# A change to a kernel

A Trainium2 kernel in raw Bass. Each change is traced through the code before it is run; then its result is given, and at the end why.

## The inputs

From the reference program:

~~~python
D_MODEL = 1024
BATCH = 1
SEQ = 1024
DEPTH = 1
DEC_BATCH = 8
DEC_SEQ = 1
PAST_LEN = 2048
PAGE_SIZE = 128
NSA_HEADS = 8
NSA_KV_HEADS = 2
NSA_GROUP = NSA_HEADS // NSA_KV_HEADS
HEAD_DIM = 64
ROPE_DIM = HEAD_DIM // 4
ROPE_THETA = 500000.0
CMP_BLOCK = 32
CMP_STRIDE = 16
SEL_BLOCK = 64
SEL_TOPN = 16
WINDOW = 512
Q_BLOCK = 128
FORCE_BONUS = 1000.0
N_NSA_ROWS = 4
DN_HEADS = 4
DN_HEAD_DIM = 128
DN_WIDTH = DN_HEADS * DN_HEAD_DIM
DN_CONV = 4
DN_CHUNK = 64
N_GROUPS = 4
EXPERTS_PER_GROUP = 8
N_EXPERTS = N_GROUPS * EXPERTS_PER_GROUP
TOP_K = 2
D_EXPERT = 512
MOE_BLOCK = 128
EPS = 1e-6
NSA_Q_COLS = NSA_HEADS * HEAD_DIM
NSA_KV_COLS = NSA_KV_HEADS * HEAD_DIM
SPLIT_SIZES = (NSA_Q_COLS,) + (NSA_KV_COLS,) * 6 + (NSA_HEADS * 3, 3 * DN_WIDTH, DN_HEADS, DN_HEADS, DN_WIDTH, D_MODEL, D_MODEL)
IN_COLS = sum(SPLIT_SIZES)
kernel_name = 'hybrid_nsa_gdn_hmoe_step'
~~~

The reference program's inputs, by name, type and shape:

~~~text
x_prompt: float32 [1, 1024, 1024]
x_sample: float32 [8, 1, 1024]
cache_nsa: float32 [1, 160, 128, 4, 2, 64]
page_table: int32 [8, 16]
state_win: float32 [1, 8, 512, 2, 2, 64]
state_dn_conv: float32 [1, 8, 3, 1536]
state_dn_S: float32 [1, 8, 4, 128, 128]
norm_mix: float32 [1, 1024]
w_in: float32 [1, 1024, 5408]
q_norm: float32 [1, 64]
k_norm: float32 [1, 3, 64]
cmp_pos: float32 [1, 2, 32, 64]
w_cmp: float32 [1, 2, 32, 64, 64]
dn_conv_w: float32 [1, 4, 1536]
dn_A_log: float32 [1, 4]
dn_dt_bias: float32 [1, 4]
dn_norm: float32 [1, 128]
w_proj_a: float32 [1, 512, 1024]
w_proj_b: float32 [1, 512, 1024]
w_out: float32 [1, 1024, 1024]
norm_ffn: float32 [1, 1024]
w_router_g: float32 [1, 1024, 4]
b_router_g: float32 [1, 4]
w_router_e: float32 [1, 1024, 32]
b_router_e: float32 [1, 32]
w_gate: float32 [1, 32, 1024, 512]
w_up: float32 [1, 32, 1024, 512]
w_down: float32 [1, 32, 512, 1024]
~~~

## The kernel

This version passes the check below. Parts that the changes do not touch are left out, as marked.

~~~python
from contextlib import ExitStack
import numpy as np
import concourse.bass as bass
from concourse import mybir
BF16 = mybir.dt.bfloat16
F32 = mybir.dt.float32
I32 = mybir.dt.int32
ALU = mybir.AluOpType
ACT = mybir.ActivationFunctionType
AX = mybir.AxisListType
P = 128
D = 1024
KD = D // P
TP = 1024
TS = 8
TT = TP + TS
NT = TP // P
# ... lines 18 to 21 left out
NH, NKV, HD = 8, 2, 64
ROT = 8
DH, DD = 4, 128
DW = DH * DD
NE, NG, EPG = 32, 4, 8
# ... lines 27 to 34 left out
MAXBLK = 53
# ... lines 36 to 39 left out
RAB, RZ, RW = 1304, 1312, 1824
def constants():
    cols, where, at = [], {}, 0
# ... lines 43 to 89 left out
CONST, WHERE = constants()
# ... lines 91 to 95 left out
    def at(self, name, offset, shape, dt=F32):
        self.n += 1
        return self.nc.alloc_sbuf_tensor_at(f"{name}_{self.n}", shape, dt, offset=offset)
# ... lines 99 to 110 left out
class Region:
    def __init__(self, L, start, end):
        self.L, self.start, self.end = L, start, end
    def __call__(self, name, shape, dt=F32):
        size = int(np.prod(shape[1:])) * (2 if dt == mybir.dt.bfloat16 else 4)
        r = self.L.at(name, self.start, shape, dt)
        self.start += (size + 31) // 32 * 32
        assert self.start <= self.end, (name, self.start, self.end)
        return r
BASE = 16512
A_HT = BASE
A_CONST = A_HT + KD * TT * 4
A_OB = A_CONST + ((CONST.shape[1] * 4 + 31) // 32) * 32
A_R = A_OB + DH * TT * 4
A_RS = A_R + NT * RW * 4
A_DN = A_RS + RW * 4
A_OA = A_DN + 12 * TT * 4
A_FREE = A_OA + DH * TT * 4
A_QT = A_DN
A_KT = A_QT + 4 * TT * 4
# ... lines 131 to 137 stand in the diff
class Steps:
    def __init__(self, engine, semaphore):
        self.engine, self.semaphore, self.n = engine, semaphore, 0
    def __call__(self, ins):
        self.n += 1
        ins.then_inc(self.semaphore, 1)
        self.engine.wait_ge(self.semaphore, self.n)
def block_project(nc, L, PS, C, constants_in, table, x_p, x_s, norm_gain, w_in, hT, R, Rs, dnT, state_conv, conv_w, A_log, dt_bias, q_norm, k_norm, state_win, ab_p, ab_s,
                  out_conv_p, out_conv_s, kv_p, kv_s, win_p, win_s):
    NC = 12
    NR = 4 + 3 * TS
    ctx = ExitStack()
    with ctx:
# ... lines 151 to 155 left out
        par_loaded, gain_loaded, act_step, dve_step, qsq_done, qss_done, mean_done, r_done, gain_ready, x_done, xg_done, rope_done, stored = map(
            sem, ("par_loaded", "gain_loaded", "act_step", "dve_step", "qsq", "qss", "mean", "r", "gain", "x", "xg", "rope", "stored"))
        x_loaded = [sem(f"x_loaded{i}") for i in range(4)]
# ... lines 159 to 161 left out
        N = Region(L, A_DN, A_OA)
        x4, junk, xn, rms, rs, ng = (N(n, [P] + d) for n, d in (("x", [4, D]), ("junk", [D]), ("xn", [2, D]), ("rms", [16]), ("rs", [16]), ("norm_gain", [KD])))
        sizes = [P] * NT + [TS]
        HEAD = WHERE["ones"][0]
        w = [L.at("w0", A_OB, [P, KD, 512]), L.at("w1", A_OA, [P, KD, 512])]
        wv = w_in.rearrange("(k p) n -> p k n", p=P)
        F = Region(L, A_FREE, A_END - 512)
# ... lines 169 to 173 left out
        gain = F("q_gain", [P, 3, HD])
# ... lines 175 to 179 left out
        tail = L.at("conv_tail", A_RS, [P, NC * P])[32:43, :]
# ... lines 181 to 184 left out
        for c, (pieces, at) in enumerate(loads):
            width = sum(b - a for a, b in pieces)
            first.append(len(units))
            if at is not None:
                for t in (range(NT + 1) if c < 6 else (NT, *range(NT))):
                    n = P if t < NT else TS
                    dst = R[:, t, at:at + width] if t < NT else Rs[0:TS, at:at + width]
                    if at == 0:
                        dst = dst.rearrange("p (j g d) -> p g j d", g=NKV, d=HD)
                    units.append((c, n, width, None, t, dst))
# ... lines 195 to 205 left out
        Z = 6
# ... lines 207 to 212 left out
        norm_at = {first[Z] + 3 + k: range(4 * k, 4 * k + 4) for k in range(6)}
# ... lines 214 to 219 left out
        def _(sp):
# ... lines 221 to 227 left out
            def tile(t):
                if t >= 4:
                    sp.wait_ge(xn_ready, t - 3)
                src = x_p[0, t * P:(t + 1) * P, :] if t < NT else x_s[:, 0, :]
                sp.dma_start(x4[0:sizes[t], t % 4, :], src).then_inc(x_loaded[t % 4], 16)
# ... lines 233 to 244 left out
            sp.dma_start(gain[:, 0, :], q_norm.unsqueeze(0).to_broadcast([P, HD])).then_inc(gain_loaded, 16)
            sp.dma_start(gain[:, 1, :], k_norm[0].unsqueeze(0).to_broadcast([P, HD])).then_inc(gain_loaded, 16)
            sp.dma_start(gain[:, 2, :], k_norm[1].unsqueeze(0).to_broadcast([P, HD])).then_inc(gain_loaded, 16)
# ... lines 248 to 261 left out
        def _(pe):
# ... lines 263 to 296 left out
            def turn(t):
# ... lines 298 to 301 left out
                for k in range(KD):
# ... lines 303 to 317 left out
            for i, (c, m_rows, n, m, t, _) in enumerate(units):
# ... lines 319 to 325 left out
                for k in range(KD):
# ... lines 327 to 334 left out
                    ins = nc.tensor.matmul(PS[i % 4][0:m_rows, 0:n], lhsT, rhs, start=(k == 0), stop=(k == KD - 1))
# ... lines 336 to 351 left out
        def _(act):
# ... lines 353 to 364 left out
            def square(t):
                n = sizes[t]
                act.wait_ge(x_loaded[t % 4], 16 * (t // 4 + 1))
# ... lines 368 to 372 left out
            for i, (c, m_rows, n, m, t, dst) in enumerate(units):
                act.wait_ge(mm_done, i + 1)
                s = PS[i % 4][0:m_rows, 0:n]
                if i in sample_units:
                    s, dst = PS[i % 4][:, 0:n], parts[:, 0:n]
# ... lines 378 to 381 left out
                nc.scalar.copy(dst, s).then_inc(act_copied, 1)
# ... lines 383 to 400 left out
        def _(pool):
            pool.wait_ge(head_loaded, 16)
            for t, n in enumerate(sizes):
                pool.wait_ge(squares_done, t + 1)
                pool.tensor_scalar(rms[0:n, t:t + 1], rms[0:n, t:t + 1], 1.0 / D, EPS, ALU.mult, ALU.add).then_inc(msq_done, 1)
# ... lines 406 to 421 left out
            for c, n, x in cases:
                pool.wait_ge(x_done, c + 1)
                for i, (at, h, slot) in enumerate(GROUPS):
                    ins = nc.gpsimd.tensor_tensor(heads(x, at, h), heads(x, at, h), gain[0:n, i:i + 1, :].to_broadcast([n, h, HD]), ALU.mult)
# ... lines 426 to 433 left out
        def _(dve):
# ... lines 435 to 532 left out
            nc.vector.tensor_scalar(gain[:, 0, :], gain[:, 0, :], HD ** -0.5, None, ALU.mult).then_inc(gain_ready, 1)
# ... lines 534 to 551 left out
def block_delta(nc, L, PS, C, dnT, ab, S_out):
    ctx = ExitStack()
    with ctx:
# ... lines 555 to 564 left out
        t, u = Region(L, A_OA, A_END - 512), Region(L, A_OB, A_R)
# ... lines 566 to 568 left out
        Wb, Bf, X = (t(n, C4) for n in ("W", "B_first", "X"))
# ... lines 570 to 901 left out
def block_delta_sample(nc, L, PS, C, state_S, dnT, ab_s, Os, S_out):
    ctx = ExitStack()
    with ctx:
# ... lines 905 to 909 left out
        t = Region(L, A_OA, A_OS)
# ... lines 911 to 988 left out
def block_gate_compress(nc, L, PS, C, dnT, Os, R, Rs, dn_norm, obT, gates_p, gates_s, qT, kT, cmp_pos, w_cmp, cpos, kv_cmp):
    ctx = ExitStack()
    with ctx:
        sem = L.signals.named("h_")
        gain_loaded, silu_done, zg_done, sq_done, ss_done, mean_done, r_done, y_done, y_tp_done, ob_copied, dve_step = map(
            sem, ("gain", "silu", "zg", "sq", "ss", "mean", "r", "y", "y_tp", "ob_copied", "dve_step"))
# ... lines 995 to 998 left out
        T = Region(L, A_FREE, A_OS)
        sq, y, gain = T("h_sq", [P, 2, DH, P]), T("h_y", [P, 2, DH, P]), T("h_gain", [P, P])
# ... lines 1001 to 1009 left out
        def _(sp):
# ... lines 1011 to 1016 left out
            sp.dma_start(gain[:, :], dn_norm.unsqueeze(0).to_broadcast([P, P])).then_inc(gain_loaded, 16)
# ... lines 1018 to 1032 left out
        def _(pool):
# ... lines 1034 to 1041 left out
            for c, n, o, z in tiles:
                pool.wait_ge(silu_done, c + 1)
                nc.gpsimd.tensor_tensor(z, z, gain[0:n, :].unsqueeze(1).to_broadcast([n, DH, P]), ALU.mult).then_inc(zg_done, 1)
# ... lines 1045 to 1131 left out
def load_pair_weights(nc, engine, w_cmp, W, loaded):
    for i in range(2):
        for t in range(2):
            for a in range(2):
                engine.dma_start(W[64 * t:64 * t + 64, i, :, a, :],
                                 w_cmp[i, 16 * a:16 * a + 16].rearrange("(q t) d e -> t d q e", t=2)[t]).then_inc(loaded, 16)
def block_cmp_norm(nc, L, PS, C, k_gain, n, B, kc, kcT, base, end, bank=0, values=None):
    ctx = ExitStack()
    with ctx:
        sem = L.signals.named(f"r{B}_")
        loaded, mean_done, r_done, k_ready, tp_done, copied, dve_step = map(sem, ("loaded", "mean", "r", "k_ready", "tp", "copied", "dve_step"))
        T = Region(L, base, end)
        gain = T("r_gain", [P, HD])
# ... lines 1145 to 1150 left out
        def _(sp):
            sp.dma_start(gain[:, :], k_gain.unsqueeze(0).to_broadcast([P, HD])).then_inc(loaded, 16)
# ... lines 1153 to 1163 left out
        def _(dve):
# ... lines 1165 to 1171 left out
            step(nc.vector.tensor_tensor(x, x, gain[0:n, :].unsqueeze(1).to_broadcast([n, 2 * B, HD]), ALU.mult))
# ... lines 1173 to 1191 left out
def block_attend_prompt(nc, L, PS, C, qT, kT, kcT, kv_cmp, R, gates, oaT):
# ... lines 1193 to 1195 left out
    with ctx:
# ... lines 1197 to 1199 left out
        T = Region(L, A_MID - 2 * TT * 4, A_OA)
        T2 = Region(L, A_FREE, A_SMALL)
# ... lines 1202 to 1229 left out
        def at(i, branch, k):
            return (CMP, SEL + k * P, WINB + (k - window(i)) * P)[branch]
# ... lines 1232 to 1255 left out
        def _(pe):
            def score(u, k):
# ... lines 1258 to 1260 left out
                for piece in seg[k]:
# ... lines 1262 to 1264 left out
                    for part in piece:
# ... lines 1266 to 1347 left out
        def _(dve):
            step = Steps(dve, dve_step)
            def maxima(u, k):
# ... lines 1351 to 1354 left out
                for piece in seg[k]:
                    dve.wait_ge(s_done, n + 1)
                    for part in piece:
# ... lines 1358 to 1421 left out
        def _(act):
            def exps(u, k):
# ... lines 1424 to 1430 left out
                for piece in seg[k]:
                    job = 3 * u + max((3, 1, 2)[part[0]] for part in piece)
# ... lines 1433 to 1435 left out
                    for part in piece:
# ... lines 1437 to 1453 left out
def load_keys(queue, cache, pages, stage, key_loaded, s):
    for p in range(HP):
        n = HP * s + p
        page = queue.value_load(pages[0:1, n:n + 1], min_val=0, max_val=cache.shape[0] - 1)
        queue.dma_start(stage[s % 3][:, p], cache[bass.ds(page, 1), :, 0:3 * P].rearrange("a t (i c) -> (a t) i c", c=P)).then_inc(key_loaded[s % 3], 16)
class Values:
    def __init__(self, nc, L, cache, pages):
# ... lines 1461 to 1464 left out
        self.tail = L.at("v_tail", A_SMALL - 1024, [P, 2, P])
        self.stage = [L.at(f"v_stage{i}", A_DN + 12288 * i, [P, n, P]) for i, n in enumerate((14, 24, 24))]
        self.pairs = L.at("v_pairs", A_R + 8192, [P, 32, P])
        self.weights = L.at("v_weights", A_R, [P, 16, P])
        homes = ((self.early, 0), (self.pairs, 16), (self.weights, 48), (self.tail, 64), (self.stage[1], 66), (self.stage[2], 90), (self.stage[0], 114))
        self.home = {first + i: tile[:, i, :] for tile, first in homes for i in range(tile.shape[1])}
    def load(self, queue, loaded, first, end):
        for n in range(first, end):
            page = queue.value_load(self.pages[0:1, n:n + 1], min_val=0, max_val=self.cache.shape[0] - 1)
            queue.dma_start(self.home[n], self.cache[bass.ds(page, 1), :, 3 * P:4 * P].rearrange("a t c -> (a t) c")).then_inc(loaded[n // 64], 16)
def block_window_keys(nc, L, PS, C, state_win, page_table, qT, kT, gates_s, qbd, snew, g64, pages, sw, cache, stage, key_loaded):
    ctx = ExitStack()
    with ctx:
# ... lines 1478 to 1480 left out
        kw = L.at("w_k", A_R, [P, TS, WIN // P, P])
        kwT = L.at("w_kT", A_R + 16384, [P, TS, WIN])
# ... lines 1483 to 1534 left out
def block_cache_keys(nc, L, PS, C, cache, pages, w_cmp, cpos, qbd, kcs, vcs, stage, key_loaded, values):
    ctx = ExitStack()
    with ctx:
# ... lines 1538 to 1540 left out
        X_ = Region(L, A_R, A_RS)
        W = X_("k_w", [P, 2, 8, 2, 64])
        T2 = [X_(f"k_T2{i}", [P, 2, 2, 8, P]) for i in range(2)]
        T3 = [X_(f"k_T3{i}", [P, PAST]) for i in range(2)]
        Y = Region(L, A_DN + 36864, A_OA - 2080)
# ... lines 1546 to 1589 left out
        def _(act):
            load_pair_weights(nc, act, w_cmp, W, w_loaded)
# ... lines 1592 to 1611 left out
        def _(pe):
# ... lines 1613 to 1623 left out
            def compress(b, c):
# ... lines 1625 to 1633 left out
                for q in range(8):
                    ins = nc.tensor.matmul(PS[6][:, c * P:(c + 1) * P], W[:, i, q, :, :].rearrange("p a e -> p (a e)"), T2[b % 2][:, i, g, q, :],
# ... lines 1636 to 1667 left out
def load_gate_weights(queue, w_in, q, wg, g_loaded):
    wv = w_in.rearrange("(k p) n -> p k n", p=P)
    for i, at in enumerate((MA0, MB0)):
        queue.dma_start(wg[q % 3][:, :, i, :], wv[:, :, at + 256 * q:at + 256 * q + 256]).then_inc(g_loaded[q % 3], 16)
def block_attend_sample(nc, L, PS, C, values, state_win, kcsT, vcs, qbd, snew, g64, sw, Rs, oaT, w_in, wg, g_loaded, w_a, wa, wa_loaded):
    ctx = ExitStack()
    with ctx:
# ... lines 1675 to 1680 left out
        X = Region(L, A_R + 40960, A_R + 49152)
        ss = L.at("b_ss", A_R + 49152, [64, PAST + 1])
        PT = L.at("b_PT", A_DN + 7168, [P, NPAGE, 64])
        wT = L.at("b_wT", A_DN + 11264, [P, WIN // P, 64])
        vw = L.at("b_vw", A_R + 24576, [P, TS, WIN // P, P])
# ... lines 1686 to 1692 left out
        def _(sp):
# ... lines 1694 to 1698 left out
            load_gate_weights(sp, w_in, 0, wg, g_loaded)
# ... lines 1700 to 1812 left out
def block_merge(nc, L, PS, C, w_in, w_b, w_out, hT, oaT, obT, mixed, wg, g_loaded, wa, wa_loaded, wo, wo_loaded):
    ctx = ExitStack()
    with ctx:
        sem = L.signals.named("x_")
        wb_loaded, mm_done, sig_done, t_done, m_done = map(sem, ("wb_loaded", "mm", "sig", "t", "m"))
        wb = L.at("x_wb", A_DN, [P, 4, D])
        T = Region(L, A_R + 32768, A_R + 41856)
        sg = [T(f"x_sig{i}", [P, 2, 512]) for i in range(2)]
        units = [(m, t0, n) for m in range(KD) for t0, n in THIRDS]
        block = ctx.enter_context(nc.Block())
        @block.sync
        def _(sp):
            sp.dma_start(wb[:, :, :], w_b.rearrange("(j p) n -> p j n", p=P)).then_inc(wb_loaded, 16)
            for q in range(1, 4):
                if q >= 3:
                    sp.wait_ge(mm_done, 6 * (q - 2))
                load_gate_weights(sp, w_in, q, wg, g_loaded)
            for i in range(2):
                sp.wait_ge(mm_done, 6 * (i + 2))
                sp.dma_start(wo[i][:, :, :], w_out[512 * i:512 * i + 512].rearrange("(k p) n -> p k n", p=P)).then_inc(wo_loaded, 16)
        @block.tensor
        def _(pe):
            for u, (m, t0, n) in enumerate(units):
# ... lines 1836 to 1841 left out
                for i in range(2):
                    for k in range(KD):
                        ins = nc.tensor.matmul(PS[b + i][:, 0:n], wg[q % 3][:, k, i, c:c + P], hT[:, k, t0:t0 + n], start=(k == 0), stop=(k == KD - 1))
# ... lines 1845 to 1857 left out
                    nc.scalar.activation(sg[u % 2][:, i, 0:n], PS[4 * (u % 2) + i][:, 0:n], ACT.Sigmoid).then_inc(sig_done, 1)
        @block.vector
        def _(dve):
            for u, (m, t0, n) in enumerate(units):
                for i in range(2):
                    dve.wait_ge(sig_done, 2 * u + i + 1)
                    nc.vector.tensor_tensor(sg[u % 2][:, i, 0:n], sg[u % 2][:, i, 0:n], PS[4 * (u % 2) + 2 + i][:, 0:n], ALU.mult).then_inc(t_done, 1)
        @block.gpsimd
        def _(pool):
# ... lines 1867 to 1873 stand in the diff
        small_loaded, scaled, zeroed, zero_stored, mm_done, x1_done, sq_done, mean_done, r_done, xn_done, h2_done, tp_done, x1T_done, lg_done, lg_copied, summed = map(
            sem, ("small", "scaled", "zeroed", "zero_stored", "mm", "x1", "sq", "mean", "r", "xn", "h2", "tp", "x1T", "lg", "lg_copied", "summed"))
        x_loaded = [sem("x_loaded0"), sem("x_loaded1")]
        h2_stored = [sem("h2_stored0"), sem("h2_stored1")]
        x1_stored = [sem(f"x1_stored{i}") for i in range(3)]
        Y = Region(L, A_HT, A_CONST)
        x = Y("o_x", [P, 2, D])
        junk = Y("o_junk", [P, D])
# ... lines 1882 to 1895 stand in the diff
        def store(sp, t):
            n = tiles[t][1]
            sp.wait_ge(h2_done, t + 1)
            sp.dma_start(h2_rows[t * P:t * P + n, :], h2p[0:n, t % 2, :]).then_inc(h2_stored[t % 2], 16)
        @block.sync
        def _(sp):
            for t, n in tiles:
                if t >= 2:
                    sp.wait_ge(x1_done, t - 1)
                src = x_p[0, t * P:(t + 1) * P, :] if t < NT else x_s[:, 0, :]
                sp.dma_start(x[0:n, t % 2, :], src).then_inc(x_loaded[t % 2], 16)
                if t == 0:
                    sp.dma_start(gain[:, :], norm_ffn.unsqueeze(0).to_broadcast([P, D])).then_inc(small_loaded, 16)
                    sp.dma_start(gk[:, :], norm_ffn.rearrange("(k p) -> p k", p=P), allow_slow_non_contiguous=True).then_inc(small_loaded, 16)
                    sp.dma_start(wr[:, :, 0:NG], w_rg.rearrange("(k p) n -> p k n", p=P)).then_inc(small_loaded, 16)
                    sp.dma_start(wr[:, :, NG:NG + NE], w_re.rearrange("(k p) n -> p k n", p=P)).then_inc(small_loaded, 16)
                    sp.dma_start(bias[:, 0:NG], b_rg.unsqueeze(0).to_broadcast([P, NG])).then_inc(small_loaded, 16)
# ... lines 1913 to 1918 stand in the diff
            sp.wait_ge(zeroed, 1)
            sp.dma_start(h2_rows[TT:TT + 1, :], zrow[:, :]).then_inc(zero_stored, 16)
            sp.wait_ge(zero_stored, 16)
        @block.tensor
        def _(pe):
            def project(t, n):
                if t >= 2:
                    pe.wait_ge(x1_done, t - 1)
                for half in range(2):
                    for k in range(KD):
                        ins = nc.tensor.matmul(PS[2 * (t % 2) + half][0:n, :], mixed[k][:, t * P:t * P + n], wo[k // 4][:, k % 4, 512 * half:512 * half + 512], start=(k == 0), stop=(k == KD - 1))
                ins.then_inc(mm_done, 1)
            pe.wait_ge(wo_loaded, 32)
            project(0, P)
            for t, n in tiles:
# ... lines 1934 to 1938 left out
                for k in range(KD):
                    ins = nc.tensor.transpose(PS[4 + k // 4][:, (k % 4) * P:(k % 4) * P + n], x1[0:n, t % 3, k * P:(k + 1) * P], C["ident"][0:n, 0:n])
# ... lines 1941 to 1946 left out
                for k in range(KD):
                    ins = nc.tensor.matmul(PS[6 + t % 2][0:n, 0:NG + NE], x1T[:, t % 2, k, 0:n], wr[:, k, :], start=(k == 0), stop=(k == KD - 1))
                ins.then_inc(lg_done, 1)
        @block.vector
        def _(dve):
            nc.vector.memset(zrow[:, :], 0.0).then_inc(zeroed, 1)
            nc.vector.memset(logits[:, NT, :], 0.0).then_inc(zeroed, 1)
            dve.wait_ge(zeroed, 2)
            def copy_logits(t, n):
                dve.wait_ge(lg_done, t + 1)
                nc.vector.scalar_tensor_tensor(logits[0:n, t, :], PS[6 + t % 2][0:n, 0:NG + NE], r[0:n, t:t + 1], bias[0:n, :], ALU.mult, ALU.add).then_inc(lg_copied, 1)
            dve.wait_ge(small_loaded, 96)
            nc.vector.tensor_tensor(wr[:, :, :], wr[:, :, :], gk[:, :].unsqueeze(2).to_broadcast([P, KD, NG + NE]), ALU.mult).then_inc(scaled, 1)
            for t, n in tiles:
                dve.wait_ge(mm_done, t + 1)
                dve.wait_ge(x_loaded[t % 2], 16 * (t // 2 + 1))
# ... lines 1963 to 1966 left out
                for half in range(2):
                    s = slice(512 * half, 512 * half + 512)
                    ins = nc.vector.tensor_tensor(x1[0:n, t % 3, s], PS[2 * (t % 2) + half][0:n, :], x[0:n, t % 2, s], ALU.add)
# ... lines 1970 to 1973 left out
                nc.vector.tensor_scalar(h2[0:n, t % 2, :], x1[0:n, t % 3, :], r[0:n, t:t + 1], None, ALU.mult).then_inc(xn_done, 1)
# ... lines 1975 to 1978 left out
        def _(act):
            for t, n in tiles:
# ... lines 1981 to 1983 left out
                nc.scalar.activation(junk[0:n, :], x1[0:n, t % 3, :], ACT.Square, accum_out=ss[0:n, t:t + 1]).then_inc(sq_done, 1)
                act.dma_start(y_p[t * P:(t + 1) * P, :] if t < NT else y_s, x1[0:n, t % 3, :]).then_inc(x1_stored[t % 3], 16)
# ... lines 1986 to 1992 left out
                act.wait_ge(s, 16 * 3)
        @block.gpsimd
        def _(pool):
            pool.wait_ge(small_loaded, 96)
            for t, n in tiles:
                pool.wait_ge(sq_done, t + 1)
                nc.gpsimd.tensor_scalar(mean[0:n, t:t + 1], ss[0:n, t:t + 1], 1.0 / D, EPS, ALU.mult, ALU.add).then_inc(mean_done, 1)
                pool.wait_ge(mean_done, t + 1)
                nc.gpsimd.tensor_tensor(r[0:n, t:t + 1], mean[0:n, t:t + 1], C["mhalf"][0:n, 0:1], ALU.pow).then_inc(r_done, 1)
# ... lines 2002 to 2022 stand in the diff
    ctx = ExitStack()
    with ctx:
# ... lines 2025 to 2031 stand in the diff
        mx, gi, den = N("mx", 1), N("gi", 1), N("den", 1)
        ga, gb = N("ga", NG), N("gb", NG)
        le, tmp, tmp2 = N("le", NE), N("tmp", NE), N("tmp2", NE)
        oh = [N("oh1", NE), N("oh2", NE)]
        m1, m2, ei = N("m1", 1), N("m2", 1), N("ei", 1)
        A = N("A", NE)
        before = Y("t_before", [P, NT1 + 1, NE])
        ex, w1 = N("ex", 1), N("w1", 1)
        count, over, end, end2, shift, eid128 = (Y("t_" + s, [P, NE]) for s in ("count", "over", "end", "end2", "shift", "eid128"))
# ... lines 2041 to 2045 left out
        Z = Region(L, A_OB + 4096, A_R)
        hot, eq, val = Z("t_hot", [P, 2 * NT1, SLOTS]), Z("t_eq", [P, 2 * NT1, MAXBLK]), Y("t_val", [P, 2 * NT1, 2, MAXBLK])
# ... lines 2048 to 2051 left out
        def _(dve):
# ... lines 2053 to 2125 left out
                ins.then_inc(hot_ready, 1)
            step(V.tensor_tensor(eb[:, :, :], cur[:, :].unsqueeze(1).to_broadcast([P, MAXOVER, NE]), C["blkid"][:, 0:MAXOVER].unsqueeze(2).to_broadcast([P, MAXOVER, NE]), ALU.is_le))
            step(V.tensor_reduce(ebs[:, :], eb[:, :, :], AX.X, ALU.add))
            V.tensor_scalar(blocks[0:1, NE:NE + MAXOVER], ebs[0:1, :], float(NE - 1), None, ALU.min)
            V.tensor_scalar(blocks[0:1, MAXBLK:MAXBLK + 1], cur[0:1, NE - 1:NE], float(NE), None, ALU.add)
            dve.wait_ge(table_done, 1)
            slot = slice(0, SLOTS)
            V.tensor_scalar(tokens[slot, 0:MAXBLK, 0], PS[3][slot, 0:MAXBLK], float(TT), None, ALU.add)
            step(V.tensor_scalar(far[slot, :], PS[3][slot, 0:MAXBLK], float(-TS), 4096.0, ALU.is_lt, ALU.mult))
            V.scalar_tensor_tensor(tokens[slot, 0:MAXBLK, 1], PS[3][slot, 0:MAXBLK], float(TS), far[slot, :], ALU.add, ALU.add)
# ... lines 2136 to 2144 stand in the diff
            nc.scalar.copy(iota[:, :], PS[2][:, 0:SLOTS]).then_inc(iota_ready, 1)
            act.wait_ge(exp_in, 1)
            nc.scalar.activation(ga[:, :, :], ga[:, :, :], ACT.Exp).then_inc(exp_done, 1)
            act.wait_ge(exp_in, 2)
            nc.scalar.activation(ex[:, :, :], ex[:, :, :], ACT.Exp).then_inc(exp_done, 1)
            act.wait_ge(weights_copied, 1)
            for j in range(3):
                nc.scalar.copy(slot_weight[SLOTS:P, :, j], slot_weight[32 * j:32 * j + 32, :, j])
        @block.tensor
        def _(pe):
# ... lines 2155 to 2157 left out
            nc.tensor.matmul(PS[0][:, 0:NE * NT1], C["strictT"], cols(A[:, :, :]), start=True, stop=False)
            nc.tensor.matmul(PS[0][:, 0:NE * NT1], C["ones"], cols(before[:, 0:NT1, :]), start=False, stop=True)
            nc.tensor.matmul(PS[1][:, 0:NE], C["ones"], before[:, NT1, :], start=True, stop=True).then_inc(rank_done, 1)
            for i in range(2 * NT1):
                n = P if i < 2 * NT else TS
                if i % (2 * NT1 // PARTS) == 0:
                    pe.wait_ge(hot_ready, i // (2 * NT1 // PARTS) + 1)
                ins = nc.tensor.matmul(PS[3][0:SLOTS, 0:2 * MAXBLK], hot[0:n, i, :], val[0:n, i, :, :].rearrange("p c b -> p (c b)"), start=(i == 0), stop=(i == 2 * NT1 - 1))
            ins.then_inc(table_done, 1)
def block_experts(nc, L, PS, C, weights, h2_rows, tokens, slot_weight, blocks, y_p, y_s):
# ... lines 2168 to 2174 stand in the diff
        T = Region(L, A_HT, A_CONST)
        x = [T(f"f_x{i}", [P, D]) for i in range(2)]
        xT = [T(f"f_xT{i}", [P, KD, SLOTS]) for i in range(2)]
        sg, a = T("f_sg", [P, 3, P]), T("f_a", [P, 3, P])
        aT = T("f_aT", [P, 3, P])
        out = [T(f"f_out{i}", [P, D]) for i in range(2)]
        gidx, sidx = (T(f"f_idx{i}", [P, 2, 2], I32) for i in range(2))
        NQ = 3 * P
        row = [slice(32 * t, 32 * t + 32) for t in range(4)]
        slot = slice(0, SLOTS)
        block = ctx.enter_context(nc.Block())
        def further(engine, each):
            n = engine.value_load(blocks[0:1, MAXBLK:MAXBLK + 1], min_val=NE, max_val=MAXBLK)
            with ExitStack() as open_tests:
                for b in range(NE, MAXBLK):
                    open_tests.enter_context(engine.If(n > b))
                    each(b)
        @block.sync
# ... lines 2193 to 2199 stand in the diff
                load(b, b % 3, b)
            def each(b):
                load(b, b % 3, sp.value_load(blocks[0:1, b:b + 1], min_val=0, max_val=NE - 1))
            further(sp, each)
        @block.gpsimd
        def _(pool):
            def gather(b):
                pool.indirect_dma_start(out=x[b % 2][slot, :], out_offset=None, in_=h2_rows,
                                        in_offset=bass.IndirectOffsetOnAxis(ap=tokens[slot, b, 0:1], axis=0),
                                        bounds_check=TT if b < 2 else TT - 1, oob_is_err=False).then_inc(x_loaded[b % 2], 16)
            def scatter(b):
                pool.wait_ge(out_act, b + 1)
                pool.wait_ge(out_dve, b + 1)
                if b >= 1:
                    pool.wait_ge(stored[1 - b % 2], 32 * ((b - 1) // 2 + 1))
                for c, y in enumerate((y_p, y_s)):
                    pool.indirect_dma_start(out=y, out_offset=bass.IndirectOffsetOnAxis(ap=tokens[slot, b, c:c + 1], axis=0), in_=out[b % 2][slot, :], in_offset=None,
                                            bounds_check=y.shape[0] - 1, oob_is_err=False, compute_op=ALU.add).then_inc(stored[b % 2], 16)
            gather(0)
            gather(1)
# ... lines 2220 to 2227 stand in the diff
            pool.wait_ge(x_loaded[1], 16 * (NE // 2 + 1))
            def each(b):
# ... lines 2230 to 2237 stand in the diff
            def transpose_rows(b, par, count):
                pe.wait_ge(x_loaded[par], 16 * count)
                if b >= 1:
                    pe.wait_ge(xT_act, b)
                    pe.wait_ge(xT_dve, b)
                for k in range(KD):
                    ins = nc.tensor.transpose(PS[k // 4][:, (k % 4) * SLOTS:(k % 4 + 1) * SLOTS], x[par][slot, k * P:(k + 1) * P], C["ident"][slot, slot])
                ins.then_inc(xt_done, 1)
            def gate_and_up(b, w, par, w_count):
                pe.wait_ge(xT_act, b + 1)
                pe.wait_ge(xT_dve, b + 1)
                pe.wait_ge(gu_loaded[w], 32 * w_count)
                for m, bank in ((wg[w], 2), (wu[w], 3)):
                    for k in range(KD):
                        for t in range(3):
                            nc.tensor.matmul(PS[bank][row[t], 0:NQ], xT[par][:, k, row[t]], m[:, k, 0:NQ], start=(k == 0), stop=(k == KD - 1))
                        for t in range(3):
                            ins = nc.tensor.matmul(PS[bank][row[3], P * t:P * t + P], xT[par][:, k, row[t]], m[:, k, NQ:FE], start=(k == 0 and t == 0), stop=(k == KD - 1 and t == 2))
# ... lines 2256 to 2261 left out
            def down(b, w, w_count):
                pe.wait_ge(aT_done, b + 1)
                pe.wait_ge(d_loaded[w], 16 * w_count)
                if b >= 1:
                    pe.wait_ge(out_act, b)
                    pe.wait_ge(out_dve, b)
                part = lambda t, k: aT[:, k, row[t]] if k < 3 else aT[:, t, row[3]]
                for k in range(4):
                    for t in range(3):
                        nc.tensor.matmul(PS[5][row[t], :], part(t, k), wd[w][:, k, 0:512], start=(k == 0), stop=(k == 3))
                    for t in range(2):
                        nc.tensor.matmul(PS[5][row[3], 256 * t:256 * t + 256], part(t, k), wd[w][:, k, 768:D], start=(k == 0 and t == 0), stop=(k == 3 and t == 1))
                for k in range(4):
                    for t in range(3):
                        nc.tensor.matmul(PS[6][row[t], 0:256], part(t, k), wd[w][:, k, 512:768], start=(k == 0), stop=(k == 3))
                    ins = nc.tensor.matmul(PS[6][row[3], 0:256], part(2, k), wd[w][:, k, 768:D], start=(k == 0), stop=(k == 3))
                ins.then_inc(down_done, 1)
            for b in range(2):
                transpose_rows(b, b, 1)
            for b in range(NE):
                gate_and_up(b, b % 3, b % 2, b // 3 + 1)
                if b >= 1:
                    down(b - 1, (b - 1) % 3, (b - 1) // 3 + 1)
                transposes(b)
                transpose_rows(b + 2, b % 2, b // 2 + 2)
            down(NE - 1, (NE - 1) % 3, (NE - 1) // 3 + 1)
# ... lines 2288 to 2295 stand in the diff
            def copy_rows(b, par):
                act.wait_ge(xt_done, b + 1)
                nc.scalar.copy(xT[par][:, 0:4, :], PS[0][:, 0:4 * SLOTS].rearrange("p (k n) -> p k n", k=4)).then_inc(xT_act, 1)
            def silu(b):
                act.wait_ge(gu_done, b + 1)
                nc.scalar.activation(sg[:, :, :], PS[2][:, 0:NQ].rearrange("p (j n) -> p j n", j=3), ACT.Silu).then_inc(silu_done, 1)
            def copy_out(b, par, count):
                act.wait_ge(down_done, b + 1)
                if b >= 2:
                    act.wait_ge(stored[par], 32 * count - 32)
                nc.scalar.copy(out[par][slot, 0:512], PS[5][slot, :])
                nc.scalar.copy(out[par][row[0], 768:D], PS[5][row[3], 0:256])
                nc.scalar.copy(out[par][row[1], 768:D], PS[5][row[3], 256:512]).then_inc(out_act, 1)
            for b in range(2):
                copy_rows(b, b)
            for b in range(NE):
                silu(b)
                if b >= 1:
                    copy_out(b - 1, (b - 1) % 2, (b - 1) // 2 + 1)
                copy_rows(b + 2, b % 2)
# ... lines 2316 to 2323 stand in the diff
            def copy_rows(b, par):
                dve.wait_ge(xt_done, b + 1)
                nc.vector.tensor_copy(xT[par][:, 4:8, :], PS[1][:, 0:4 * SLOTS].rearrange("p (k n) -> p k n", k=4)).then_inc(xT_dve, 1)
            def weighted(b, weight):
                dve.wait_ge(silu_done, b + 1)
                nc.vector.tensor_tensor(a[:, :, :], sg[:, :, :], PS[3][:, 0:NQ].rearrange("p (j n) -> p j n", j=3), ALU.mult).then_inc(prod_done, 1)
                dve.wait_ge(prod_done, b + 1)
                nc.vector.tensor_tensor(a[:, :, :], a[:, :, :], weight.to_broadcast([P, 3, P]), ALU.mult).then_inc(a_done, 1)
            def copy_out(b, par, count):
                dve.wait_ge(down_done, b + 1)
                if b >= 2:
                    dve.wait_ge(stored[par], 32 * count - 32)
                nc.vector.tensor_copy(out[par][slot, 512:768], PS[6][slot, 0:256])
                nc.vector.tensor_copy(out[par][row[2], 768:D], PS[6][row[3], 0:256]).then_inc(out_dve, 1)
            def copies(b):
                dve.wait_ge(at_done, b + 1)
                nc.vector.tensor_copy(aT[:, :, :], PS[4][:, 0:NQ].rearrange("p (j n) -> p j n", j=3)).then_inc(aT_done, 1)
            for b in range(2):
                copy_rows(b, b)
            for b in range(NE):
                weighted(b, slot_weight[:, b, :].unsqueeze(2))
                if b >= 1:
                    copy_out(b - 1, (b - 1) % 2, (b - 1) // 2 + 1)
                copies(b)
                copy_rows(b + 2, b % 2)
            copy_out(NE - 1, 1, NE // 2)
# ... lines 2350 to 2357 stand in the diff
    whole = nc.alloc_psum_tensor("psum", [P, 4096], F32)
    PS = [whole[:, 512 * i:512 * i + 512] for i in range(8)] + [whole[:, :]]
    table = L.at("constants", A_CONST, [P, CONST.shape[1]])
    C = {name: table[:, a:a + n] for name, (a, n) in WHERE.items()}
    hT = L.at("hT", A_HT, [P, KD, TT])
    R = L.at("R", A_R, [P, NT, RW])
    Rs = L.at("Rs", A_RS, [TS, RW])
    dnT = L.at("dnT", A_DN, [P, 12, TT])
    ab_p = L.at("ab_p", A_END - 512, [P, NT, 8])
    ab_s = L.at("ab_s", A_END - 256, [TS, 1, 8])
    rows = lambda ap: ap.rearrange("b t i g d -> b t (i g d)")
    block_project(nc, L, PS, C, I["shape_constants"], table, I["x_prompt"], I["x_sample"], I["norm_mix"][0], I["w_in"][0], hT, R, Rs, dnT, I["state_dn_conv"][0], I["dn_conv_w"][0], I["dn_A_log"][0], I["dn_dt_bias"][0],
                  I["q_norm"][0], I["k_norm"][0], rows(I["state_win"][0]), ab_p, ab_s, O["conv_prompt"][0, 0], O["conv_sample"][0],
                  rows(O["kv_prompt"][0])[0], rows(O["kv_sample"][0])[:, 0], rows(O["win_prompt"][0])[0], rows(O["win_sample"][0]))
    obT = L.at("obT", A_OB, [P, DH, TT])
    Os = L.at("Os", A_OS, [TS, DW])
    block_delta(nc, L, PS, C, dnT, ab_p, O["S_prompt"][0, 0])
    block_delta_sample(nc, L, PS, C, I["state_dn_S"][0], dnT, ab_s, Os, O["S_sample"][0])
    L.signals.renew()
    S = Region(L, A_SMALL, A_END)
# ... lines 2378 to 2381 left out
    block_gate_compress(nc, L, PS, C, dnT, Os, R, Rs, I["dn_norm"][0], obT, gates_p, gates_s, qT, kT, I["cmp_pos"][0], I["w_cmp"][0], cpos, kv_cmp)
    block_cmp_norm(nc, L, PS, C, I["k_norm"][0, 2], NCP, 1, kv_cmp[0:NCP, 0:1, :], kcT, A_FREE, A_SMALL)
    block_attend_prompt(nc, L, PS, C, qT, kT, kcT, kv_cmp, R, gates_p, oaT)
    L.signals.renew()
    Z = Region(L, A_FREE, A_SMALL)
    kcs, vcs, kcsT, qbd = Z("kcs", [P, TS, P]), Z("vcs", [P, TS, P]), Z("kcsT", [P, TS, P]), Z("qbd", [P, TS, 64])
    snew, g64 = Z("snew", [64, 2]), Z("g64", [64, 3])
    pages = Z("pages", [1, TS * NPAGE], I32)
    sw = L.at("sw", A_OA - 2080, [64, WIN + 1])
    wg = [L.at(f"x_wg{i}", at, [P, KD, 2, 256]) for i, at in enumerate((A_R, A_DN + 16384, A_DN + 32768))]
    wa = L.at("x_wa", A_R + 16384, [P, 4, D])
    wo = [L.at(f"o_w{i}", at, [P, 4, D]) for i, at in enumerate((A_DN + 16384, A_DN + 32768))]
    g_loaded = [nc.alloc_semaphore(f"g_loaded{i}") for i in range(3)]
    wa_loaded, wo_loaded = nc.alloc_semaphore("wa_loaded"), nc.alloc_semaphore("wo_loaded")
    cache = I["cache_nsa"][0].rearrange("n t i g d -> n t (i g d)")
# ... lines 2397 to 2399 left out
    block_window_keys(nc, L, PS, C, rows(I["state_win"][0]), I["page_table"], qT, kT, gates_s, qbd, snew, g64, pages, sw, cache, stage, key_loaded)
    block_cache_keys(nc, L, PS, C, cache, pages, I["w_cmp"][0], cpos, qbd, kcs, vcs, stage, key_loaded, values)
    block_cmp_norm(nc, L, PS, C, I["k_norm"][0, 2], NCS, TS, kcs[0:NCS, :, :], kcsT, A_R + 24576, A_R + 40960, 4, values)
    block_attend_sample(nc, L, PS, C, values, rows(I["state_win"][0]), kcsT, vcs, qbd, snew, g64, sw, Rs, oaT, I["w_in"][0], wg, g_loaded, I["w_proj_a"][0], wa, wa_loaded)
    L.signals.renew()
    lo, hi = L.at("mixed_lo", A_R + 41856, [P, 4, TT]), L.at("mixed_hi", A_FREE, [P, 4, TT])
    mixed = [(lo, hi)[m // 4][:, m % 4, :] for m in range(KD)]
    block_merge(nc, L, PS, C, I["w_in"][0], I["w_proj_b"][0], I["w_out"][0], hT, oaT, obT, mixed, wg, g_loaded, wa, wa_loaded, wo, wo_loaded)
    K = Region(L, A_OB, A_R)
    logits, tokens, weight, blocks = K("logits", [P, NT + 1, NG + NE]), K("tokens", [P, MAXBLK + 2, 2], I32), K("weight", [P, NT + 1, 2]), K("blocks", [1, 64], I32)
# ... lines 2410 to 2418 stand in the diff
        "norm_mix", "w_in", "q_norm", "k_norm", "cmp_pos", "w_cmp", "dn_conv_w", "dn_A_log", "dn_dt_bias", "dn_norm",
        "w_proj_a", "w_proj_b", "w_out", "norm_ffn", "w_router_g", "b_router_g", "w_router_e", "b_router_e",
        "w_gate", "w_up", "w_down"]
_OUTS = [("y_prompt", (1, TP, D)), ("y_sample", (TS, 1, D)), ("kv_prompt", (1, 1, TP, 4, NKV, HD)), ("kv_sample", (1, TS, 1, 4, NKV, HD)),
         ("win_prompt", (1, 1, WIN, 2, NKV, HD)), ("win_sample", (1, TS, WIN, 2, NKV, HD)),
         ("conv_prompt", (1, 1, 3, 3 * DW)), ("conv_sample", (1, TS, 3, 3 * DW)),
         ("S_prompt", (1, 1, DH, DD, DD)), ("S_sample", (1, TS, DH, DD, DD))]
def kernel(**inputs):
    import concourse.bacc as bacc
# ... lines 2428 to 2436 left out
~~~

## The check

Each version is built for the chip and then run in the instruction-level simulator with its race detector on. The run must end, and the outputs must be finite and agree with the reference within bounds. A version can fail by a data race, a semaphore race, a deadlock, NaN or inf, wrong values, a read of memory that it has not written, or a refusal by the build. The simulator fills memory that was never written with NaN and refuses most reads of bytes that still belong to an earlier tile. The race detector takes semaphore waits and drains, with what follows from them, as order. Queue order serves between TensorE's matmuls and transposes, except in the row-tile case below; on another engine it does not order a compute instruction's write after an earlier compute instruction's read, whatever the distance. It also counts as data races, when nothing orders them, two engines on one PSUM bank and 32-partition quadrant, reads included; two matmuls from different row tiles of one tiling mode into one bank and quadrant; and two Pool instructions in which different Q7 cores both read or both write the same 16 partitions, the cores being counted from each operand's start partition. A wait on an engine's compute instruction covers its earlier compute instructions. Most reads of SBUF or PSUM bytes last written under another tensor's name are refused, padding included.

## Change 1, to the kernel above

~~~diff
--- before.py
+++ after.py
@@ -131,7 +131,7 @@
 A_MID = A_KT + 4 * TT * 4
 A_END = 229344
 THIRDS = [(TT // 3 * i, TT // 3) for i in range(3)]
-A_W = A_R + (NT + 1) * D * 4
+A_PIECE = A_R + 128
 A_SMALL = A_END - 4096
 A_OS = A_SMALL - 2048
 GROUPS = ((Q0, 8, 0), (KS0, 2, 8), (KW0, 2, 10))
@@ -1867,7 +1867,7 @@
             for u, (m, t0, n) in enumerate(units):
                 pool.wait_ge(t_done, 2 * u + 2)
                 nc.gpsimd.tensor_tensor(mixed[m][:, t0:t0 + n], sg[u % 2][:, 0, 0:n], sg[u % 2][:, 1, 0:n], ALU.add).then_inc(m_done, 1)
-def block_out(nc, L, PS, C, x_p, x_s, norm_ffn, w_rg, w_re, b_rg, b_re, mixed, wo, wo_loaded, h2_rows, logits, y_p, y_s):
+def block_out(nc, L, PS, C, weights, x_p, x_s, norm_ffn, w_rg, w_re, b_rg, b_re, mixed, wo, wo_loaded, h2_rows, logits, y_p, y_s):
     ctx = ExitStack()
     with ctx:
         sem = L.signals.named("o_")
@@ -1882,14 +1882,15 @@
         h2 = Y("o_h2", [P, 2, D])
         x1T = Y("o_x1T", [P, 2, KD, P])
         gain = Y("o_gain", [P, D])
-        Z = Region(L, A_R, A_R + 32768)
-        x1 = Z("o_x1", [P, 3, D])
+        load_gate, load_up, load_down = weights[5:]
+        x1 = L.at("o_x1", A_OB + 4096, [P, 3, D])
+        h2p = L.at("o_h2p", A_PIECE + 32768, [P, 2, D])
+        zrow = L.at("o_zero", A_RS, [1, D])
+        Z = Region(L, A_PIECE + 147456, A_SMALL)
         wr = Z("o_wr", [P, KD, NG + NE])
         gk = Z("o_gk", [P, KD])
         bias = Z("o_bias", [P, NG + NE])
-        h2p = Z("o_h2p", [P, 2, D])
-        by_row = lambda x: x.rearrange("p (k j r) -> p k r j", k=KD // 2, r=2)
-        zrow = Z("o_zero", [1, D])
+        by_row = lambda x: x.rearrange("p (j k) -> p k j", k=KD)
         ss, mean, r = Z("o_ss", [P, 16]), Z("o_mean", [P, 16]), Z("o_r", [P, 16])
         tiles = [(t, P) for t in range(NT)] + [(NT, TS)]
         block = ctx.enter_context(nc.Block())
@@ -1913,6 +1914,8 @@
                     sp.dma_start(bias[:, NG:NG + NE], b_re.unsqueeze(0).to_broadcast([P, NE])).then_inc(small_loaded, 16)
                 if t >= 1:
                     store(sp, t - 1)
+                if t in (2, 3, 4, 5):
+                    (load_gate, load_up, load_down, load_gate)[t - 2](sp, t // 5, t // 5)
             store(sp, NT)
             sp.wait_ge(h2_stored[0], 16 * 5)
             sp.wait_ge(h2_stored[1], 16 * 4)
@@ -2002,21 +2005,24 @@
                 pool.wait_ge(xn_done, t + 1)
                 if t >= 2:
                     pool.wait_ge(h2_stored[t % 2], 16 * (t // 2))
-                nc.gpsimd.tensor_tensor(h2p[0:n, t % 2, :].rearrange("p (k r j) -> p k r j", k=KD // 2, r=2), by_row(h2[0:n, t % 2, :]), by_row(gain[0:n, :]),
+                nc.gpsimd.tensor_tensor(h2p[0:n, t % 2, :].rearrange("p (k j) -> p k j", k=KD), by_row(h2[0:n, t % 2, :]), by_row(gain[0:n, :]),
                                         ALU.mult).then_inc(h2_done, 1)
 def expert_weights(L, w_gate, w_up, w_down):
     sem = L.signals.named("f_")
     gu_loaded, d_loaded = ([sem(n + str(i)) for i in range(3)] for n in ("gu_loaded", "d_loaded"))
-    W = [L.at(f"f_W{i}", A_R + 49152 * i, [P, 3 * 4096]) for i in range(3)]
-    wg, wu = ([w[:, o:o + 4096].rearrange("p (k n) -> p k n", k=KD) for w in W] for o in (0, 4096))
-    wd = [w[:, 8192:12288].rearrange("p (k n) -> p k n", k=4) for w in W]
+    piece = lambda name, i, k: L.at(f"f_{name}", A_PIECE + 16384 * i, [P, k, 4096 // k])
+    wg, wu = ([piece(name, i, KD) for i in at] for name, at in (("wg", (0, 7, 5)), ("wu", (1, 2, 6))))
+    wd = [piece("wd", i, 4) for i in (4, 3, 8)]
     of = lambda w, e: w[bass.ds(e, 1)]
-    def load_gate_and_up(queue, i, e):
-        for dst, w in ((wg[i], w_gate), (wu[i], w_up)):
-            queue.dma_start(dst.rearrange("p (k r) n -> p k (r n)", r=2), of(w.rearrange("e (k p r) n -> e p k (r n)", p=P, r=2), e).rearrange("a p k n -> (a p) k n")).then_inc(gu_loaded[i], 16)
+    def load_rows(queue, dst, w, i, e):
+        queue.dma_start(dst[i][:, :, :], of(w.rearrange("e (p k) n -> e p k n", p=P), e).rearrange("a p k n -> (a p) k n")).then_inc(gu_loaded[i], 16)
+    def load_gate(queue, i, e):
+        load_rows(queue, wg, w_gate, i, e)
+    def load_up(queue, i, e):
+        load_rows(queue, wu, w_up, i, e)
     def load_down(queue, i, e):
-        queue.dma_start(wd[i], of(w_down.rearrange("e (k p) n -> e p k n", p=P), e).rearrange("a p k n -> (a p) k n")).then_inc(d_loaded[i], 16)
-    return wg, wu, wd, gu_loaded, d_loaded, load_gate_and_up, load_down
+        queue.dma_start(wd[i][:, :, :], of(w_down.rearrange("e (k p) n -> e p k n", p=P), e).rearrange("a p k n -> (a p) k n")).then_inc(d_loaded[i], 16)
+    return wg, wu, wd, gu_loaded, d_loaded, load_gate, load_up, load_down
 def block_route(nc, L, PS, C, logits, weight, tokens, slot_weight, blocks, weights):
     NT1 = NT + 1
     PARTS = 3
@@ -2025,7 +2031,7 @@
         sem = L.signals.named("t_")
         step_sem, exp_in, exp_done, a_ready, rank_done, iota_done, iota_ready, hot_ready, table_done, weights_copied = map(
             sem, ("step", "exp_in", "exp", "a_ready", "rank", "iota", "iota_ready", "hot_ready", "table", "weights_copied"))
-        load_gate_and_up, load_down = weights[5:]
+        load_gate, load_up, load_down = weights[5:]
         Y = Region(L, A_HT, A_CONST)
         g, e = logits[:, :, 0:NG], logits[:, :, NG:NG + NE]
         N = lambda name, n: Y("t_" + name, [P, NT1, n])
@@ -2136,9 +2142,11 @@
             V.tensor_copy(slot_weight[slot, :, :], PS[3][slot, MAXBLK:2 * MAXBLK].unsqueeze(2).to_broadcast([SLOTS, MAXBLK, 3])).then_inc(weights_copied, 1)
         @block.sync
         def _(sp):
-            for e in range(3):
-                load_gate_and_up(sp, e, e)
-                load_down(sp, e, e)
+            load_up(sp, 1, 1)
+            load_down(sp, 1, 1)
+            load_gate(sp, 2, 2)
+            load_up(sp, 2, 2)
+            load_down(sp, 2, 2)
         @block.scalar
         def _(act):
             act.wait_ge(iota_done, 1)
@@ -2168,7 +2176,7 @@
     ctx = ExitStack()
     with ctx:
         sem = L.signals.named("f_")
-        wg, wu, wd, gu_loaded, d_loaded, load_gate_and_up, load_down = weights
+        wg, wu, wd, gu_loaded, d_loaded, load_gate, load_up, load_down = weights
         xt_done, xT_act, xT_dve, gu_done, silu_done, prod_done, a_done, at_done, aT_done, down_done, out_act, out_dve, gidx_ready, sidx_ready, scattered = map(
             sem, ("xt", "xT_act", "xT_dve", "gu", "silu", "prod", "a", "at", "aT", "down", "out_act", "out_dve", "gidx", "sidx", "scattered"))
         x_loaded, stored = ([sem(n + str(i)) for i in range(2)] for n in ("x_loaded", "stored"))
@@ -2193,7 +2201,8 @@
         def _(sp):
             def load(b, w, e):
                 sp.wait_ge(gu_done, b - 2)
-                load_gate_and_up(sp, w, e)
+                load_gate(sp, w, e)
+                load_up(sp, w, e)
                 sp.wait_ge(down_done, b - 2)
                 load_down(sp, w, e)
             for b in range(3, NE):
@@ -2220,8 +2229,9 @@
             for b in range(NE):
                 pool.wait_ge(xt_done, b + 1)
                 gather(b + 2)
-                if b >= 1:
-                    scatter(b - 1)
+                if b >= 2:
+                    scatter(b - 2)
+            scatter(NE - 2)
             scatter(NE - 1)
             pool.wait_ge(stored[1], 32 * (NE // 2))
             pool.wait_ge(x_loaded[0], 16 * (NE // 2 + 1))
@@ -2230,8 +2240,8 @@
                 pool.wait_ge(xt_done, b + 1)
                 gather(b + 2)
                 scatter(b)
+                pool.wait_ge(x_loaded[b % 2], 16 * (b // 2 + 2))
                 pool.wait_ge(stored[b % 2], 32 * (b // 2 + 1))
-                pool.wait_ge(x_loaded[b % 2], 16 * (b // 2 + 2))
             further(pool, each)
         @block.tensor
         def _(pe):
@@ -2288,8 +2298,8 @@
             def each(b):
                 gate_and_up(b, b % 3, b % 2, b // 3 + 1)
                 transposes(b)
+                down(b, b % 3, b // 3 + 1)
                 transpose_rows(b + 2, b % 2, b // 2 + 2)
-                down(b, b % 3, b // 3 + 1)
             further(pe, each)
         @block.scalar
         def _(act):
@@ -2316,8 +2326,8 @@
             copy_out(NE - 1, 1, NE // 2)
             def each(b):
                 silu(b)
+                copy_out(b, b % 2, b // 2 + 1)
                 copy_rows(b + 2, b % 2)
-                copy_out(b, b % 2, b // 2 + 1)
             further(act, each)
         @block.vector
         def _(dve):
@@ -2350,8 +2360,8 @@
             def each(b):
                 weighted(b, slot_weight[:, b, :].unsqueeze(2))
                 copies(b)
+                copy_out(b, b % 2, b // 2 + 1)
                 copy_rows(b + 2, b % 2)
-                copy_out(b, b % 2, b // 2 + 1)
             further(dve, each)
 def build(nc, I, O):
     L = Layout(nc)
@@ -2410,9 +2420,9 @@
     slot_weight = K("slot_weight", [P, MAXBLK, 3])
     assert K.start <= A_OB + 4096
     h2_rows = nc.dram_tensor("h2_rows", [TT + 1, D], F32, kind="Internal").ap()
-    block_out(nc, L, PS, C, I["x_prompt"], I["x_sample"], I["norm_ffn"][0], I["w_router_g"][0], I["w_router_e"][0],
+    weights = expert_weights(L, I["w_gate"][0], I["w_up"][0], I["w_down"][0])
+    block_out(nc, L, PS, C, weights, I["x_prompt"], I["x_sample"], I["norm_ffn"][0], I["w_router_g"][0], I["w_router_e"][0],
               I["b_router_g"][0], I["b_router_e"][0], mixed, wo, wo_loaded, h2_rows, logits, O["y_prompt"][0], O["y_sample"][:, 0])
-    weights = expert_weights(L, I["w_gate"][0], I["w_up"][0], I["w_down"][0])
     block_route(nc, L, PS, C, logits, weight, tokens, slot_weight, blocks, weights)
     block_experts(nc, L, PS, C, weights, h2_rows, tokens, slot_weight, blocks, O["y_prompt"][0], O["y_sample"][:, 0])
 _INS = ["x_prompt", "x_sample", "cache_nsa", "page_table", "state_win", "state_dn_conv", "state_dn_S",
~~~

### Trace

1. The hunks, in order.
- `A_W` goes and `A_PIECE = A_R + 128` comes.
- `block_out` takes `weights`. `x1` moves to `A_OB + 4096`, `h2p` to `A_PIECE + 32768`, `zrow` to `A_RS`. `wr`, `gk`, `bias`, `ss`, `mean`, `r` move to a region at `A_PIECE + 147456`. `by_row` becomes `(j k) -> k j`.
- SP of `block_out` issues four weight loads at t = 2..5.
- The `h2p` write follows the new row order.
- `expert_weights` has nine pieces of 16384 bytes and separate `load_gate` and `load_up`.
- `block_route` issues the other five loads.
- `block_experts` unpacks the new tuple, SP calls both loads, the scatter lags by two, and `further` is reordered on four engines.
- `build` calls `expert_weights` before `block_out`.

2. Address map, relative to A_R, from the printed constants.
- `NT * RW * 4` = 8·1824·4 = 58368, so A_RS = 58368.
- A_DN = 58368 + 7296 = 65664.
- `12 * TT * 4` = 12·1032·4 = 49536, so A_OA = 115200.
- `DH * TT * 4` = 16512, so A_FREE = 131712.
- A_PIECE = 128. Piece i starts at 128 + 16384·i: 128, 16512, 32896, 49280, 65664, 82048, 98432, 114816, 131200. The last ends at 147584.

3. What is still live when `block_out` starts?
- `mixed_lo` at 41856, 4·1032·4 = 16512 bytes, spans 41856..58368.
- `mixed_hi` at A_FREE spans 131712..148224.
- `wo[0]` at A_DN + 16384 spans 82048..98432, and `wo[1]` spans 98432..114816. These coincide with pieces 5 and 6.

4. Do the early loads hit any of these? t = 2 is `load_gate(sp, 0, 0)`, piece 0 (128..16512). t = 3 is `load_up` 0, piece 1 (16512..32896). t = 4 is `load_down` 0, piece 4 (65664..82048), ending where `wo[0]` starts. t = 5 is `load_gate` 1 (5//5 = 1), piece 7 (114816..131200), between `wo[1]` and A_FREE. All four miss the live tensors. `x_wg`, `x_wa`, `x_wb`, `oaT` and the `x_sig` tiles belong to the merge block, which is over.

5. The moved work tiles.
- `h2p`: 2·1024·4 = 8192 bytes at 32896..41088, short of `mixed_lo` at 41856.
- `zrow`: 58368..62464, starting exactly where `mixed_lo` ends.
- `x1`: 3·4096 = 12288 bytes at A_OB + 4096..A_OB + 16384, inside A_OB..A_R (16512). `assert K.start <= A_OB + 4096` guards its lower side, and `obT` is dead by then.

6. The region `Z = Region(L, A_PIECE + 147456, A_SMALL)` starts at 147584. `wr` is `[P, KD, NG + NE]` = 8·36·4 = 1152 bytes, so 147584..148736. Does it clear `mixed_hi`? That ends at 148224. The overlap is 148224 − 147584 = 640 bytes on every partition. The constants check out: A_FREE + 16512 = 148224, and `lo, hi = ... L.at("mixed_hi", A_FREE, [P, 4, TT])` is unchanged.

7. Which part of `mixed` is that? Row m = 7 is index 3 of `mixed_hi`, at 131712 + 3·4128 = 144096. (147584 − 144096)/4 = 872, so columns 872..1031 of `mixed[7]` are covered by `wr`.

8. Who writes and reads there? SP at t = 0 issues `sp.dma_start(wr[:, :, 0:NG], ...)` and `wr[:, :, NG:NG + NE]`, with no wait on any reading of `mixed`. DVE then scales all of `wr` in place after `dve.wait_ge(small_loaded, 96)`. Flat elements 0..159 of `wr` are all written by these.
PE's `project(t, n)` reads `mixed[k][:, t * P:t * P + n]` for k = 0..7. For t = 0 the columns are 0..127, clean. For t = 5 they are 640..767, clean. For t = 6 they are 768..895, and at k = 7 columns 872..895 lie in `wr`. For t = 7 and t = 8 (1024..1031) every or nearly every column does.

9. Is this reported first as a race or as a read of another tile's bytes? `project(6)` waits `pe.wait_ge(x1_done, 5)`. DVE raises `x1_done` only in its tile loop, which follows `dve.wait_ge(small_loaded, 96)`, so the read is ordered after the DMA writes. The scaling carries its own `scaled` increment and precedes the first addition on DVE. Lines 1963 to 1966 are left out, but a wait on a later DVE instruction covers the earlier ones. The merge block's writes to `mixed` precede this block. So the order is fixed: written as `mixed_hi`, overwritten as `o_wr`, read as `mixed_hi`. No pair is left loose, and the read is certain.

10. Remaining places. The row order: `h2p` position k·128 + j holds feature 8j + k, and transposing chunk k puts j on the partition. `"e (p k) n -> e p k n"` puts row 8p + k at partition p, so they match. `gu_loaded[i]` gets 16 from the gate and 16 from the up projection, meeting `32 * w_count`.

11. The route loads: `wu[1]` is piece 2, over `h2p`; `wd[1]` is piece 3, over `mixed_lo` and `zrow`; `wd[2]` is piece 8, over `mixed_hi`. They are issued in the next block, after SP's waits on `h2_stored` and `zero_stored`.

12. Scatter lag: in trip b the pool issues `scatter(b - 2)` after `xt_done` reaches b + 1, and the PE raises that in trip b − 2. `copy_out(b - 1)` needs the store of b − 3, issued in pool trip b − 1 on `xt_done` ≥ b. No cycle appears. In `further`, PE, ACT and DVE are swapped alike, so their orders still agree.

13. Space: the region needs 1152 + 32 + 160 + 3·64 = 1536 bytes, ending at A_R + 149120. The width of CONST is left out, so the margin to A_SMALL cannot be formed.

14. Weighing: the map in steps 6 to 9 gives a certain failure on every schedule. `project(6)` reads bytes of `mixed_hi` last written under `o_wr`. Were the read allowed, the values would be wrong instead. The forecast is a refused read of another tile's data.

Verdict before the run: it reads memory that it has not written, or goes out of bounds (chance of passing: 4 in 100).

### Result

The version read memory that it had not written, or went out of bounds.

~~~text
RuntimeError: Attempt to read data for sbuf tensor mixed_hi_172_16028 (id: 177) accessed memory that's potentially conflicting with
  - o_wr_198_16935 (line 98, 
~~~

## Trying a fix

Steps 6 to 9 found this: the read tensor is `mixed_hi` (id 177), the conflicting one `o_wr` (198), where the message is cut. The small tiles need 1536 bytes clear of both; behind `zrow`, below `A_DN`, 3200 stand free whatever CONST's width, unlike above `mixed_hi`.

~~~diff
--- before.py
+++ after.py
@@ -1887,5 +1887,5 @@
         h2p = L.at("o_h2p", A_PIECE + 32768, [P, 2, D])
         zrow = L.at("o_zero", A_RS, [1, D])
-        Z = Region(L, A_PIECE + 147456, A_SMALL)
+        Z = Region(L, A_RS + 4096, A_DN)
         wr = Z("o_wr", [P, KD, NG + NE])
         gk = Z("o_gk", [P, KD])
~~~

Relative to `A_R`, the region now fills 62464 to 64000: after `zrow`, before early piece 4 at 65664, and clear of `mixed_lo`, `mixed_hi`, `h2p` and `wo`. It lies in piece 3, which `block_route` loads only after this block, as the kernel before the change already loaded weights over `o_wr`. The remaining risk is a second fault in the early loads, the scatter lag or left-out lines; the printed counts show none. Chance of passing: 88 in 100.

The patched version passed the check.

The run confirms that the small tiles at `A_RS + 4096` pass together with the other hunks; it proves none of those hunks alone, and the patched version was not run on a chip. The patch cures the fault: the bytes of `mixed[7]` are no longer overwritten before they are read. It adds no wait and gives up neither an early load nor an overlap. The printed lines show no other place to mend.

## Why change 1 failed

The deciding rule is the check's: most reads of SBUF or PSUM bytes last written under another tensor's name are refused, as this matmul's read of `mixed[7]` was. The order was already fixed, so this is no race. Holding back the load of `wr` until the last read of `mixed[7]` would not have helped either: DVE passes `dve.wait_ge(small_loaded, 96)` before it can raise `x1_done`, and `project(2)` waits for `x1_done`, so the kernel would deadlock. Before the change, `Z = Region(L, A_R, A_R + 32768)` kept `wr` below `mixed_lo` at A_R + 41856. By the code's addresses a chip would multiply router weights as activations (not run).

The trace in hindsight. The forecast was right. Steps 6 to 8 decided it and hold, and step 9 separated a refused read from a race. Step 9 rests partly on left-out lines: the `x1_done` increment in DVE's loop is not printed, though its place there follows from PE's waits and the loop. The result settles that this read is refused, but it does not confirm t = 6 as the first reader. Step 13 left the margin to A_SMALL open; the patched version does not depend on it. No second fault was named, and the patched version passed the check.

To carry over. When a change moves scratch tiles to fixed addresses beside a tensor still being read, add up both ends in bytes and find the first loop trip whose slice reaches the shared part.
